# A change to a kernel

A Trainium2 kernel in raw Bass. Each change is traced through the code before it is run; then its result is given, and at the end why.

## The inputs

From the reference program:

~~~python
D_MODEL = 1024
BATCH = 1
SEQ = 256
DEPTH = 1
M_HEADS = 4
M_HEAD_DIM = 128
M_WIDTH = M_HEADS * M_HEAD_DIM
M_CONV = 4
M_CHUNK = 64
A_HEADS = 8
A_HEAD_DIM = 64
A_WIDTH = A_HEADS * A_HEAD_DIM
MOBA_BLOCK = 256
MOBA_TOPK = 3
Q_BLOCK = 64
ROPE_THETA = 10000.0
D_FF = ((8 * D_MODEL + 3 * 256 - 1) // (3 * 256)) * 256
N_MOD = 6
IN_SPLITS = (M_WIDTH, M_WIDTH, M_WIDTH, M_WIDTH, M_HEADS, M_HEADS, A_WIDTH, A_WIDTH, A_WIDTH, D_MODEL, D_MODEL)
D_IN = 4 * M_WIDTH + 2 * M_HEADS + 3 * A_WIDTH + 2 * D_MODEL
F_GATE_OFFSET = 4 * M_WIDTH + M_HEADS
RMS_EPS = 1e-6
POOL_WINDOWS = (2, 4, 8, 16)
N_POOL_GROUPS = len(POOL_WINDOWS)
POOL_GROUP_DIM = D_MODEL // 8
POOL_WIDTH = N_POOL_GROUPS * POOL_GROUP_DIM
SSD_WIDTH = D_MODEL
SSD_HEAD_DIM = 64
SSD_HEADS = SSD_WIDTH // SSD_HEAD_DIM
SSD_GROUPS = 2
HEADS_PER_GROUP = SSD_HEADS // SSD_GROUPS
SSD_STATE = 128
SSD_CONV = 4
SSD_CHUNK = 128
CONV_DIM = SSD_WIDTH + 2 * SSD_GROUPS * SSD_STATE
PEER_HEADS = 8
D_KEY = 256
def setup_inputs(seed=0):
    out = dict(first_inputs(seed))
    for name, value in second_inputs(seed + 1).items():
        if name != "x":
            out[name + "_2"] = value
    return out
def setup_inputs(seed=0):
    import zlib
    import numpy as np
    out = dict(_drawn_inputs(seed))
    spreads = {}
    factors = {'ada_b': 2.704,
     'norm1_g': 8.0,
     'norm2_g': 7.099,
     'conv_b': 64.0,
     'm_norm_g': 8.0,
     'norm_mix_2': 6.003,
     'norm_ffn_2': 22.064,
     'pool_b_2': 8.0,
     'pool_scale_2': 3.61,
     'conv_b_2': 21.836,
     'd_skip_2': 200.0,
     'ssd_norm_2': 36.118,
     'norm_final_2': 25.711}
    for name, (base, spread) in spreads.items():
        noise = np.random.default_rng([zlib.crc32(name.encode()), seed]).standard_normal(out[name].shape)
        drawn = base * np.exp(spread * noise) if base else spread * noise
        out[name] = jnp.asarray(drawn.astype(out[name].dtype))
    for name, factor in factors.items():
        out[name] = (out[name] * factor).astype(out[name].dtype)
    return out
~~~

## The kernel

This version passes the check below. Parts that the changes do not touch are left out, as marked.

~~~python
from contextlib import ExitStack, contextmanager
import concourse.bass as bass
from concourse import mybir
F32 = mybir.dt.float32
F32R = mybir.dt.float32r
I32 = mybir.dt.int32
U32 = mybir.dt.uint32
ALU = mybir.AluOpType
ACT = mybir.ActivationFunctionType
AX = mybir.AxisListType
P = 128
T = 256
NT = T // P
D = 1024
KC = D // P
MH, MD = 4, 128
# ... lines 17 to 22 left out
POOLS = (2, 4, 8, 16)
NPOOL = len(POOLS)
XBC = 12
MIXC = NPOOL + KC
# ... lines 27 to 47 left out
STREAM = (("gates", 1), ("tok", 16), ("feat", 28), ("proj", 8), ("wout", 8), ("gateup", 44), ("down", 22),
          ("dt", 1), ("win2", 24), ("wout2", 12), ("query", 16), ("expert_down", 128), ("expert_up", 128))
UNITS = sum(n for _, n in STREAM)
SLOTS = 4
HALF = 512
RING_A = (("ssq1", 1), ("mixers", 40), ("ssq2", 1), ("gate", 22),
          ("ssq_both", 1), ("win2_z", 8), ("ssd_decay", 20), ("x_scale", 1), ("ssq_ssd", 1), ("ssq_ffn", 1), ("query", 16),
          ("experts", 128), ("ssq_final", 1))
RING_D = (("gates", 1), ("tok", 8), ("qk", 8), ("gate_cols", 1), ("attn_scores", 8), ("m_decay", 4), ("m_scores", 4),
          ("m_out", 4), ("ymT", 4), ("proj", 16), ("wout", 8), ("up", 22), ("down", 4), ("dt", 1), ("xbc", 12), ("dt_cols", 1),
          ("xs_tok", 4), ("cb", 2), ("ssd", 8), ("pool", 4), ("wout2", 4), ("scores", 16), ("picksT", 3))
BANKS = 4
# ... lines 60 to 65 stand in the diff
def starts(stages):
    at, n = {}, 0
    for name, count in stages:
        at[name] = n
        n += count
    return at
A_AT, D_AT = starts(RING_A), starts(RING_D)
BESIDE_Z = {8: ("qkT", 0), 9: ("qkT", 2), 10: ("qkT", 4), 11: ("qkT", 6), 17: ("probsT", 0), 18: ("probsT", 2),
            19: ("probsT", 4), 20: ("probsT", 6), 21: ("attn", 0), 22: ("attn", 2)}
MIXER_BANKS = {}
for _u in range(2 * MH, Z_N):
    MIXER_BANKS["z", _u] = A_AT["mixers"] + len(MIXER_BANKS)
    if _u in BESIDE_Z:
        for _k in range(2):
            MIXER_BANKS[BESIDE_Z[_u][0], BESIDE_Z[_u][1] + _k] = A_AT["mixers"] + len(MIXER_BANKS)
# ... lines 81 to 84 left out
class Count:
    def __init__(self):
        self.n = 0
        self.loop = None
    def value(self, back=0):
        return self.n - back if self.loop is None else self.loop + (self.n - back)
@contextmanager
def repeat(eng, times, per):
    before = {c: c.n for c in per}
# ... lines 94 to 100 left out
class Own:
    def __init__(self, eng, sem):
        self.eng, self.sem, self.count = eng, sem, Count()
    def __call__(self, ins):
        ins.then_inc(self.sem, 1)
        self.count.n += 1
        self.eng.wait_ge(self.sem, self.count.value())
class Fill:
    def __init__(self, pe, psum, ready, drained):
        self.pe, self.psum, self.ready, self.drained, self.count = pe, psum, ready, drained, Count()
    def bank(self):
        n = self.count.n
        self.count.n += 1
        assert n >= BANKS or self.count.loop is None
        if n >= BANKS:
            self.pe.wait_ge(self.drained, self.count.value(BANKS))
        return self.psum[:, n % BANKS, :]
    def full(self, ins):
        ins.then_inc(self.ready, 1)
class Empty:
    def __init__(self, eng, psum, ready, drained):
        self.eng, self.psum, self.ready, self.drained, self.count = eng, psum, ready, drained, Count()
    def bank(self):
        n = self.count.n
        self.count.n += 1
        self.eng.wait_ge(self.ready, self.count.value())
        return self.psum[:, n % BANKS, :]
    def free(self, ins, settle=False):
        ins.then_inc(self.drained, 1)
        if settle:
            self.eng.wait_ge(self.drained, self.count.value())
def two_mixers_program(nc, x, c, c_2, pos, cols_in, bias_tok, pool_w, keys, ada, ada2, gates, tok, feat, proj,
                       wout, gateup, down, dt, win2, wout2, query, expert_down, expert_up, out):
    with ExitStack() as ctx:
        def sb(name, shape, dt=F32):
            return ctx.enter_context(nc.sbuf_tensor(name, shape, dt))
        sems = {}
        def sem(name):
            if name not in sems:
                sems[name] = ctx.enter_context(nc.semaphore(name))
            return sems[name]
        psA = ctx.enter_context(nc.psum_tensor("psA", [P, BANKS, 512], F32))
# ... lines 143 to 148 left out
        RAW, HI, LO, X_AT, M_AT, H_AT, ARENA = 0, 4096, 6144, 8192, 10240, 12288, 16384
# ... lines 150 to 152 left out
        xT = at_place("xT", X_AT, KC * T)[:, :].rearrange("p (k t) -> p k t", t=T)
        mT = at_place("mT", M_AT, KC * T)[:, :].rearrange("p (k t) -> p k t", t=T)
# ... lines 155 to 159 left out
        ones = sb("ones", [P, P])
# ... lines 161 to 163 left out
        mods = sb("mods", [P, 2, 48])
        scale_cols = sb("scale_cols", [P, 2, KC])
        eps = sb("eps", [P, 1])
        late = sb("late", [P, 2304])
        taken = [0]
        def part(tensor, at, *shape):
            n = 1
            for s in shape:
                n *= s
            v = tensor[:, at:at + n]
            names = "abcd"[:len(shape)]
            if len(shape) > 1:
                v = v.rearrange(f"p ({' '.join(names)}) -> p {' '.join(names)}",
                                **{k: s for k, s in zip(names[1:], shape[1:])})
            return v
# ... lines 179 to 186 left out
        ADA_SLOTS = 4
# ... lines 188 to 194 left out
        xn = temp(KC, T)
# ... lines 196 to 218 left out
        after = ADA_SLOTS * D + 2 * D
# ... lines 220 to 224 left out
        mixT = part(arena, at, MIXC, T)
# ... lines 226 to 232 left out
        xn2 = part(arena, at, KC, T)
# ... lines 234 to 247 left out
        mix_hi, mix_lo = split_in("mix", ADA_SLOTS * D + 4096, MIXC)
# ... lines 249 to 259 left out
        small = part(late, 2048, 256)
        m_cols = part(small, 0, 2, MH, NT)
        mx = part(small, 16, 16)
        nmx = part(small, 32, 16)
        sums = part(small, 48, 16)
        rsums = part(small, 64, 16)
        m_stat = part(small, 80, 5, NT * MH)
        s_cols = part(small, 128, 2, NT, SH)
        a_col = part(small, 192, 2)
        both_w = part(small, 208, KC, 2)
# ... lines 270 to 275 stand in the diff
        inv_diag = rms[:, :].rearrange("p (t n) -> p t n", t=NT)
        x_diag = rinv[:, :].rearrange("p (t n) -> p t n", t=NT)
        pos_i = sb("pos_i", [P, NT], I32)
        scores = part(arena, 28672, NT, 2 * QH, NK)
        eq = part(arena, 28672, TOPK, NT * QH, TOPK)
        iota_k = rms[:, P:2 * P]
# ... lines 282 to 295 left out
        GROUPS = 2
# ... lines 297 to 308 left out
        a_ready, a_drained = sem("a_ready"), sem("a_drained")
        d_ready, d_drained = sem("d_ready"), sem("d_drained")
        block = ctx.enter_context(nc.Block())
        @block.sync
        def _(sp):
            sp.dma_start(cols[:, :], cols_in[:, :]).then_inc(sem("cols_in"), 16)
            sp.dma_start(c_row[:, 0, :], c.broadcast_to([P, D])).then_inc(sem("c_in"), 16)
            units, adas = Count(), Count()
            def load(src):
                n = units.n
                units.n += 1
                if n >= SLOTS:
                    v = 2 * (n - SLOTS) + 2
                    sp.wait_ge(lo_ready, v if units.loop is None else units.loop * 2 + v)
                sp.dma_start(raw[:, n % SLOTS * 1024:(n % SLOTS + 1) * 1024], src).then_inc(raw_full[n % SLOTS], 16)
            def load_ada(src):
                n = adas.n
                adas.n += 1
                if n >= ADA_SLOTS:
                    sp.wait_ge(ada_used, adas.value(ADA_SLOTS))
                sp.dma_start(ada_ring[:, n % ADA_SLOTS, :], src).then_inc(ada_full[n % ADA_SLOTS], 16)
# ... lines 330 to 340 left out
            sp.dma_start(xT[:, :, :], x[:, :, :]).then_inc(sem("x_in"), 16)
# ... lines 342 to 347 left out
            sp.dma_start(pos_i[:, :], pos[:, :]).then_inc(sem("pos_in"), 16)
            sp.dma_start(b_tok, bias_tok.rearrange("a b -> () (a b)").broadcast_to([P, 2048]).rearrange(
                "p (a b) -> p a b", a=TOK_BLOCKS)).then_inc(sem("b_tok_in"), 16)
            sp.dma_start(c_row[:, 1, :], c_2.broadcast_to([P, D])).then_inc(sem("c_in"), 16)
# ... lines 352 to 365 left out
            stream(lambda u: down[u], 8, lambda u: ada[u + 40])
            stream(lambda u: down[u + 8], 8, lambda u: ada2[u + 30])
            for j in range(6):
                load(down[16 + j])
# ... lines 370 to 373 left out
            sp.wait_ge(d_drained, D_AT["down"] + 4)
            sp.dma_start(pool_wt, pool_w[:, :, :]).then_inc(sem("pool_w_in"), 16)
            sp.dma_start(keysT, keys[:, :, :]).then_inc(sem("keys_in"), 16)
            stream(lambda u: wout2[u], 12)
            for u in range(16):
                load(query[u])
                if u % 2 == 1:
# ... lines 381 to 389 stand in the diff
            own(nc.gpsimd.memset(ident[:, :], 0.0))
            own(nc.gpsimd.affine_select(out=ident[:, :], in_=ident[:, :], compare_op=ALU.not_equal, fill=1.0,
                                        base=0, pattern=[[-1, P]], channel_multiplier=1))
            own(nc.gpsimd.memset(mask_ts[:, :], 0.0))
            own(nc.gpsimd.memset(mask_st[:, :], 0.0))
# ... lines 395 to 398 left out
            nc.gpsimd.memset(ones[:, :], 1.0).then_inc(sem("consts"), 1)
            halves = Count()
            def lower_weights(n_units):
                for _ in range(2 * n_units):
                    n = halves.n
                    halves.n += 1
                    pool.wait_ge(hi_ready, halves.value())
                    s = n % SLOTS
# ... lines 407 to 415 stand in the diff
                    lower_weights(4)
        @block.scalar
        def _(act):
            A = Empty(act, psA, a_ready, a_drained)
            own = Own(act, sem("act_own"))
# ... lines 421 to 424 left out
            halves = Count()
# ... lines 426 to 428 left out
            def split_half():
# ... lines 430 to 433 left out
                if n % 2 == 0:
                    at = 16 * (n // 8 + 1)
                    act.wait_ge(raw_full[n // 2 % SLOTS], at if halves.loop is None else halves.loop * 2 + at)
                nc.scalar.copy(w_hi[:, n % SLOTS * HALF:(n % SLOTS + 1) * HALF],
                               raw[:, n % 8 * HALF:(n % 8 + 1) * HALF]).then_inc(hi_ready, 1)
# ... lines 439 to 464 stand in the diff
                    act.wait_ge(sem("xn_ready"), norm_modulated.n)
                    nc.scalar.activation(h_hi[:, j, :], sq[:, j, :], ACT.Identity, bias=shifts[:, j:j + 1],
                                         scale=1.0).then_inc(sem("h_hi"), 1)
            norm_modulated.n = 0
            split(1)
            act.wait_ge(sem("eps_set"), 1)
            norm_modulated("ssq1", xn, mods[:, 0, 0:KC], lambda k: (sem("x_in"), 16))
            def log1p_exp(k):
                n = MH if k == 0 else SH
                act.wait_ge(sem("row_abs"), k + 1)
                nc.scalar.activation(r_e[0:n, :], r_abs[0:n, :], ACT.Exp, scale=-1.0).then_inc(sem("row_exp"), 1)
                if k == 0:
                    split(1)
                act.wait_ge(sem("row_u"), k + 1)
                nc.scalar.activation(r_l[0:n, :], r_u[0:n, :], ACT.Ln).then_inc(sem("row_ln"), 1)
            split(2)
# ... lines 481 to 484 left out
            nc.scalar.activation(r_e[0:MH, :], r_t[0:MH, :], ACT.Exp, scale=-1.0).then_inc(sem("exp_m"), 1)
# ... lines 486 to 492 left out
            for j in range(2 * MH):
# ... lines 494 to 497 left out
                nc.scalar.activation(b[:, T:2 * T], b[:, 0:T], ACT.Identity,
                                     bias=col("b_feat", j)).then_inc(sem("qk_biased"), 1)
            def m_silu(first):
                for j in range(first, first + 4):
                    act.wait_ge(d_drained, D_AT["qk"] + j + 1)
                    nc.scalar.activation(convT[:, j, :], convT[:, j, :], ACT.Silu,
                                         bias=col("conv_b", j)).then_inc(sem("m_qk"), 1)
            def softmax_exp(first):
                act.wait_ge(sem("nmx"), first // 4 + 1)
# ... lines 507 to 512 left out
            def m_decay_exp(first):
                for h in range(first, first + 2):
                    act.wait_ge(sem("m_args"), h + 1)
                    for t in range(NT):
                        a = mw[:, h, 0:T] if t == 0 else mw[:, h, T:3 * P]
                        nc.scalar.activation(a, a, ACT.Exp, bias=m_cols[:, 0, h, t:t + 1]).then_inc(sem("m_w"), 1)
            def z_sigmoid(a, b):
                act.wait_ge(a_drained, MIXER_BANKS["z", b - 1] + 1)
                nc.scalar.activation(zT[:, a:b, :], zT[:, a:b, :], ACT.Sigmoid).then_inc(sem("sig_ready"), 1)
            def m_root():
                act.wait_ge(sem("m_ms"), 1)
                nc.scalar.activation(m_stat[:, 3, :], m_stat[:, 2, :], ACT.Sqrt, bias=eps[:, 0:1],
                                     scale=1.0 / MD).then_inc(sem("m_rms"), 1)
# ... lines 526 to 531 left out
            for u in range(8, Z_N):
                split_half()
                A.free(nc.scalar.activation(zT[:, u, :], A.bank()[:, 0:T], ACT.Identity,
                                            bias=col("b_feat", u)))
                if u in BESIDE_Z:
                    step, first = BESIDE_Z[u]
# ... lines 538 to 547 left out
                if u == 24:
                    act.wait_ge(a_drained, MIXER_BANKS["attn", 3] + 1)
# ... lines 550 to 552 left out
            for j in range(MH):
                act.wait_ge(d_drained, D_AT["ymT"] + j + 1)
# ... lines 555 to 557 left out
            def upper_m(j):
                act.wait_ge(sem("merged"), j + 1)
                nc.scalar.copy(h_hi[:, j, :], mT[:, j, :]).then_inc(sem("m_hi"), 1)
            for j in range(KC):
                split(1)
                if j >= 1:
# ... lines 564 to 571 stand in the diff
            def gate(j):
                split(2)
                A.free(nc.scalar.activation(fT[:, j, :], A.bank()[:, 0:T], ACT.Silu))
            next_stage()
            for j in range(2):
                gate(j)
            f_upper(0)
            with repeat(act, 5, {A.count: 4, halves: 16}) as i:
# ... lines 580 to 583 left out
            for at, n, src in ((0, T, mask_st[:, :]), (T, P, mask_st[:, 0:P])):
                nc.scalar.copy(mask_r[:, at:at + n], src).then_inc(sem("decay_consts"), 1)
            nc.scalar.copy(ident_r, ident[:, :]).then_inc(sem("decay_consts"), 1)
            for at in (0, P, 2 * P):
                nc.scalar.copy(u_rows[0:LOW_ROWS + SH, at:at + P],
                               mask_st[0:LOW_ROWS + SH, P:T]).then_inc(sem("decay_consts"), 1)
# ... lines 590 to 597 stand in the diff
            nc.scalar.activation(a_col[0:SH, 0:1], col("a_log", parts=SH), ACT.Exp).then_inc(sem("a_exp"), 1)
            log1p_exp(1)
            def xbc_silu(j):
                act.wait_ge(d_drained, D_AT["xbc"] + j + 1)
                nc.scalar.activation(xbcT[:, j, :], xbcT[:, j, :], ACT.Silu,
                                     bias=col("conv_b2", j)).then_inc(sem("xbc"), 1)
            split(8)
# ... lines 605 to 609 left out
            for j in range(2, XBC - 2, 2):
                split(1)
# ... lines 612 to 620 left out
            act.wait_ge(d_drained, D_AT["dt_cols"] + 1)
            for h in range(SH):
                if h % 2 == 0 and h // 2 < NPOOL:
                    A.free(nc.scalar.copy(z2T[:, Z2_POOL + h // 2, :], A.bank()[:, 0:T]))
                if h >= 4:
                    act.wait_ge(d_ready, D_AT["ssd"] + (h - 4) // 2 + 1)
                b = A.bank()
                nc.scalar.activation(ssd_w[:, h % 4, 0:T], b[:, 0:T], ACT.Exp, bias=s_cols[:, 0, 0, h:h + 1])
                A.free(nc.scalar.activation(ssd_w[:, h % 4, T:3 * P], b[:, T:3 * P], ACT.Exp,
                                            bias=s_cols[:, 0, 1, h:h + 1]))
                if h % 2 == 1 and h // 2 < NPOOL:
                    split(1)
            def upper_mix(j):
                nc.scalar.copy(mix_hi[:, j, :], mixT[:, j, :]).then_inc(sem("mix_hi"), 1)
            def upper_pool():
# ... lines 636 to 645 stand in the diff
                act.wait_ge(sem("ssd_normed"), j - NPOOL + 1)
# ... lines 647 to 654 stand in the diff
                b = A.bank()
                if j >= 4:
                    act.wait_ge(d_ready, D_AT["scores"] + j - 4 + 1)
                A.free(nc.scalar.copy(xn2[:, j % 4, :], b[:, 0:T]))
            act.wait_ge(d_drained, D_AT["scores"] + 2 * QH)
            next_stage()
            def activate(dst):
                split(1)
                A.free(nc.scalar.activation(dst, A.bank()[:, 0:T], ACT.Gelu))
            with repeat(act, EARLY // 4, {A.count: 4, halves: 8}) as i:
                for j in range(4):
                    activate(U[:, i * 4 + j, :])
                    nc.scalar.copy(U[:, i * 4 + (j + P - LATE), :], ones[:, :].unsqueeze(1).broadcast_to([P, 2, P]))
            with repeat(act, 2, {A.count: 4, halves: 8}) as i:
# ... lines 669 to 676 left out
            for j in range(P - LATE + EARLY, P, 2):
                nc.scalar.copy(arena[:, j * T:(j + 2) * T],
                               ones[:, :].unsqueeze(1).broadcast_to([P, 4, P])).then_inc(sem("last_ones"), 1)
# ... lines 680 to 693 left out
            act.wait_ge(a_drained, A_AT["experts"] + P)
# ... lines 695 to 701 left out
            for h in range(2):
                act.wait_ge(sem("y_banks"), 2 * h + 1)
                nc.scalar.copy(y_tok[:, 0, h * HALF:(h + 1) * HALF], psA[:, 2 * h, :]).then_inc(sem("y_first"), 1)
            squares(xT[:, :, :], U[:, 0:KC, :], lambda k: (sem("x_final"), k + 1))
            roots_of("ssq_final")
        @block.vector
        def _(dve):
            Dr = Empty(dve, psD, d_ready, d_drained)
# ... lines 710 to 712 left out
            V.memset(eps[:, :], EPS).then_inc(sem("eps_set"), 1)
# ... lines 714 to 717 left out
            def ada_block(which, j):
# ... lines 719 to 722 left out
                dve.wait_ge(ada_full[s], at if ada_n.loop is None else ada_n.loop * 4 + at)
                V.scalar_tensor_tensor(out=ada_ring[:, s, :], in0=ada_ring[:, s, :], scalar=1.0,
                                       in1=c_row[:, which, :], op0=ALU.mult, op1=ALU.mult,
                                       accum_out=mods[:, which, bass.ds(j, 1)]).then_inc(ada_used, 1)
            lows = Count()
# ... lines 728 to 734 left out
                                    ALU.subtract).then_inc(lo_ready, 1)
            def ada_bias(which, lo, hi, bias, blocks):
                dve.wait_ge(ada_used, blocks)
                own(V.tensor_tensor(mods[:, which, lo * KC:hi * KC], mods[:, which, lo * KC:hi * KC],
                                    col(bias, lo * KC, (hi - lo) * KC), ALU.add))
# ... lines 740 to 764 stand in the diff
                    if j < KC:
                        V.scalar_tensor_tensor(out=xn_[:, j, :], in0=xT[:, j, :], scalar=gain[:, j:j + 1],
                                               in1=inverse, op0=ALU.mult,
                                               op1=ALU.mult).then_inc(sem("xn_ready"), 1)
                    if j >= 1:
                        norm_modulated.n += 1
                        dve.wait_ge(sem("h_hi"), norm_modulated.n)
# ... lines 772 to 778 stand in the diff
            dve.wait_ge(sem("c_act"), 1)
            with repeat(dve, 3, {ada_n: 4}) as i:
                for j in range(4):
                    ada_block(0, i * 4 + j)
            inverse_1 = inverse_root("ssq1")
# ... lines 784 to 787 left out
            norm_modulated("ssq1", xn, scale_cols[:, 0, :], mods[:, 0, 0:KC])
            own(V.memset(r_s[0:SH, :], 0.0))
            b = Dr.bank()
            V.tensor_scalar(r_i[0:MH, :], b[0:MH, 0:T], col("b_i", parts=MH), None, ALU.add)
            Dr.free(V.tensor_scalar(r_f[0:MH, :], b[32:32 + MH, 0:T], col("b_f", parts=MH), None, ALU.add),
                    settle=True)
            def log1p_exp(k, n, beside=None):
# ... lines 795 to 797 left out
                V.tensor_scalar(r_u[0:n, :], r_e[0:n, :], 1.0, None, ALU.add).then_inc(sem("row_u"), 1)
# ... lines 799 to 814 left out
            V.tensor_tensor(r_t[R, :], r_abs[R, :], r_u[R, :], ALU.add).then_inc(sem("m_rows"), 1)
# ... lines 816 to 844 left out
            for t in range(NT):
# ... lines 846 to 853 left out
                V.tensor_tensor(halves[:, 1, :, :], turn[:, 0, 1, :, :], turn[:, 1, 0, :, :],
                                ALU.add).then_inc(sem("roped"), 1)
# ... lines 856 to 862 left out
            def conv_pair(j, dst, weights, at, biased=None):
# ... lines 864 to 870 left out
                for back in range(CONV):
                    for k in range(2):
# ... lines 873 to 875 left out
                        else:
                            dve.wait_ge(own.sem, own.count.value(1 if back < CONV - 1 else 1 - k))
                            ins = V.scalar_tensor_tensor(out=dst[:, j + k, back:T], in0=banks[k][:, 0:T - back],
# ... lines 879 to 892 left out
            dve.sem_inc(sem("m_cols"), 1)
# ... lines 894 to 905 left out
            for h in range(MH):
# ... lines 907 to 909 left out
                dve.sem_inc(sem("m_args"), 1)
# ... lines 911 to 935 left out
            dve.sem_inc(sem("m_ms"), 1)
# ... lines 937 to 945 left out
            dve.wait_ge(d_drained, D_AT["ymT"] + MH)
# ... lines 947 to 953 left out
            for j in range(KC):
                Dr.free(V.tensor_tensor(mT[:, j, :], Dr.bank()[:, 0:T], zT[:, Z_GA + j, :], ALU.mult))
                Dr.free(V.tensor_tensor(xn[:, j, :], Dr.bank()[:, 0:T], zT[:, Z_GB + j, :], ALU.mult), settle=True)
                V.tensor_tensor(mT[:, j, :], mT[:, j, :], xn[:, j, :], ALU.add).then_inc(sem("merged"), 1)
# ... lines 958 to 962 left out
            def residual(j, bank, gate_col):
                return V.scalar_tensor_tensor(out=xT[:, j, :], in0=bank, scalar=gate_col[:, j:j + 1],
                                              in1=xT[:, j, :], op0=ALU.mult, op1=ALU.add)
            def residual_all(gate_col):
                for k in range(BANKS):
# ... lines 968 to 978 stand in the diff
                    lower_weights()
            lower_weights()
            norm_modulated("ssq2", xn, scale_cols[:, 1, :], mods[:, 0, 3 * KC:4 * KC])
            both = both_w.rearrange("p k c -> p c k")
            own(V.memset(both[:, 0, :], 1.0))
            own(V.tensor_tensor(both[:, 1, :], col("normf", 0, KC), col("normf", 0, KC), ALU.mult))
            V.tensor_scalar(both[:, 1, :], both[:, 1, :], EPS, None, ALU.add).then_inc(sem("both_w"), 1)
# ... lines 986 to 988 left out
            def up_chunk(j, behind=True):
                b = Dr.bank()
                dve.wait_ge(a_drained, j + (A_AT["gate"] + 1))
                Dr.free(V.tensor_tensor(fT[:, j, :], b[:, 0:T], fT[:, j, :], ALU.mult))
# ... lines 993 to 1003 left out
            V.tensor_tensor(picks_r, ident[:, 0:SH], ident[:, LOW_ROWS:LOW_ROWS + SH],
                            ALU.add).then_inc(sem("decay_consts"), 1)
# ... lines 1006 to 1028 left out
            V.tensor_tensor_scan(r_u[S, :], r_t[S, :], r_s[S, :], 0.0, ALU.add, ALU.add).then_inc(sem("dt_rows"), 1)
# ... lines 1030 to 1054 left out
            def ssd_weights(j):
                g = j // (KC // SG)
                dve.wait_ge(a_drained, decay_bank(2 * j + 1) + 1)
# ... lines 1058 to 1060 left out
            def ssd_out(j):
                Dr.free(V.scalar_tensor_tensor(out=mixT[:, NPOOL + j, :], in0=xbcT[:, j, :], scalar=col("d_skip", j),
                                               in1=Dr.bank()[:, 0:T], op0=ALU.mult, op1=ALU.add), settle=True)
                V.tensor_tensor(mixT[:, NPOOL + j, :], mixT[:, NPOOL + j, :], z2T[:, Z2_Z + j, :],
                                ALU.mult).then_inc(sem("ssd_y"), 1)
            bufs = [pool_a, pool_b]
            def pool_sums(g):
                if g == 0:
                    dve.wait_ge(a_drained, pool_bank(NPOOL - 1) + 1)
# ... lines 1070 to 1091 left out
            for g in range(NPOOL):
                Dr.free(V.tensor_scalar(mixT[:, g, :], Dr.bank()[:, 0:T], col("pool_b", g), col("pool_scale", g),
                                        ALU.add, ALU.mult))
            def lower_mix(j):
                dve.wait_ge(sem("mix_hi"), j + 1)
                lower(mix_lo[:, j, :], mixT[:, j, :], mix_hi[:, j, :], "mix_lo")
            for j in range(NPOOL):
                lower_mix(j)
            inverse = inverse_root("ssq_ssd")
            for j in range(KC + 1):
                if j < KC:
                    y = mixT[:, NPOOL + j, :]
                    V.scalar_tensor_tensor(out=y, in0=y, scalar=col("ssd_norm", j), in1=inverse, op0=ALU.mult,
# ... lines 1105 to 1114 stand in the diff
                Dr.free(V.tensor_copy(scores[:, :, j, :], Dr.bank()[:, 0:NT * NK].rearrange("p (t n) -> p t n", t=NT)),
                        settle=j == 2 * QH - 1)
                if j % 2 == 0:
                    ada_block(1, j // 2 + 40)
            ada_bias(1, 5, 6, "ada_b2", 96)
            own(V.tensor_tensor_scan(iota_k, ones[:, :], mask_ts[:, 0:P], -1.0, ALU.add, ALU.max))
            def step(fn):
                for t in range(NT):
                    dve.wait_ge(own.sem, own.count.value(1))
                    dve.sem_inc(sem("top_steps"), 1)
                    fn(t).then_inc(own.sem, 1)
                    own.count.n += 1
            def top16(vals, ids, src, spare):
                step(lambda t: V.max(vals(t)[:, 0:8], src(t)))
                step(lambda t: V.max_index(ids(t)[:, 0:8], vals(t)[:, 0:8], src(t)))
# ... lines 1130 to 1146 left out
            dve.wait_ge(own.sem, own.count.value())
# ... lines 1148 to 1170 left out
            def one_hots(t):
# ... lines 1172 to 1175 left out
                first, second = hot[:, n % GROUPS, 0, :, :], hot[:, n % GROUPS, 1, :, :]
# ... lines 1177 to 1190 left out
            def multiply_late(j):
# ... lines 1192 to 1195 left out
                V.tensor_tensor(U[:, j, :], b[:, T:2 * T], U[:, j, :], ALU.mult).then_inc(a_drained, 1)
                dve.wait_ge(a_drained, late_n.value() + (A_AT["experts"] + P - LATE))
            one_hots(0)
            dve.wait_ge(a_drained, A_AT["experts"] + P - LATE)
# ... lines 1200 to 1229 left out
            for h in range(2):
                dve.wait_ge(sem("y_banks"), 2 * h + 2)
                V.tensor_copy(y_tok[:, 1, h * HALF:(h + 1) * HALF], psA[:, 2 * h + 1, :]).then_inc(sem("y_second"), 1)
            for k in range(BANKS):
# ... lines 1234 to 1236 left out
                residual(2 * k + 1, b[:, T:2 * T], mods[:, 1, 5 * KC:6 * KC]).then_inc(sem("x_final"), 1)
            scaled(mT, xT, col("norm_final", 0, KC), inverse_root("ssq_final"), "y_ready")
        @block.tensor
        def _(pe):
            A = Fill(pe, psA, a_ready, a_drained)
            Dr = Fill(pe, psD, d_ready, d_drained)
            mm = nc.tensor.matmul
            halves = Count()
            norms = Count()
# ... lines 1246 to 1256 left out
            def product(o, w, m, start, stop, opens=False):
                first = mm(o, w[0], m[0], start=start, stop=False, skip_group_check=True)
                if opens:
                    begun(first)
                mm(o, w[0], m[1], start=False, stop=False, skip_group_check=True)
                return mm(o, w[1], m[0], start=False, stop=stop, skip_group_check=True)
            def inverse_rows(o, diag, signal, n):
                for t in range(NT):
# ... lines 1265 to 1284 stand in the diff
                        pe.wait_ge(*ready(first + k))
                    done = product(b[:, 0:T], [part_[:, k * P:(k + 1) * P] for part_ in w],
                                   [part_[:, first + k, :] for part_ in rhs],
                                   start=first + k == 0, stop=last and k == 3, opens=k == 0)
                return done
            def unit(R, rhs, ready=None, beside=None):
                b = R.bank()
                for h in range(2):
                    done = half_blocks(b, half(), rhs, 4 * h, h == 1, ready)
                    if h == 1:
                        R.full(done)
                    if beside:
                        beside(h)
            def columns(R, n, rhs, second=None, ends=True, ready=None):
                per = 4 if second is None else 8
# ... lines 1300 to 1325 left out
            def row_blocks(n, rhs, ready, behind_first=None):
                banks = [Dr.bank() for _ in range(BANKS)]
                def one(k, first=False, last=False):
                    pe.wait_ge(*ready(k))
                    row_unit(banks, [part_[:, k, :] for part_ in rhs], first, last, Dr)
                one(0, first=True)
                if behind_first:
                    behind_first()
                turns, rest = divmod(n - 2, 4)
                with repeat(pe, turns, {halves: 8}) as i:
                    for j in range(4):
                        one(i * 4 + (j + 1))
                for j in range(rest):
                    one(turns * 4 + 1 + j)
                one(n - 1, last=True)
                stage_ends()
# ... lines 1342 to 1374 left out
            def attn_scores(h):
                pe.wait_ge(a_drained, MIXER_BANKS["qkT", 2 * (h // 2) + 1] + 1)
# ... lines 1377 to 1397 left out
            def attn_out(pr):
                b = A.bank()
                for z in range(2):
                    h = 2 * pr + z
                    pe.wait_ge(a_drained, MIXER_BANKS["probsT", h] + 1)
# ... lines 1403 to 1408 left out
            def m_out(h):
                pe.wait_ge(d_drained, D_AT["m_scores"] + h + 1)
# ... lines 1411 to 1424 left out
            for u in range(8, Z_N):
# ... lines 1426 to 1428 left out
                if u in BESIDE_Z:
                    step, first = BESIDE_Z[u]
                    for j in range(2):
                        in_ring_a[step](first + j)
                if u in in_ring_d:
                    step, first = in_ring_d[u]
                    for j in range(2):
                        step(first + j)
            stage_ends()
            with repeat(pe, 2, {halves: 8, Dr.count: 8}):
                for _ in range(8):
                    b = Dr.bank()
                    y = [part_[:, _ % 2 * 4:_ % 2 * 4 + 4, :] for part_ in (y_hi, y_lo)]
                    ready = (lambda k: (sem("y_lo"), 4 + k + 1)) if _ == 0 else None
# ... lines 1443 to 1453 stand in the diff
            def dt_cols():
                pe.wait_ge(sem("dt_rows"), 1)
                b = Dr.bank()
                for k, src in ((0, r_u), (1, r_i)):
                    for t in range(NT):
                        at = (k * NT + t) * SH
                        last = nc.tensor.transpose(b[:, at:at + SH], src[0:SH, t * P:(t + 1) * P],
                                                   ident[0:SH, 0:SH])
                Dr.full(last)
# ... lines 1463 to 1503 left out
            for j in range(KC + 1):
                if j < NPOOL:
                    unit(A, h_parts)
                    if j == NPOOL - 1:
# ... lines 1508 to 1511 left out
                if j == KC - 1:
                    A.full(inverse_rows(A.bank(), x_diag, "x_diag", 0))
                if j >= 1:
                    ssd_pair(j - 1)
            pe.wait_ge(sem("pool_w_in"), 16)
            for g in range(NPOOL):
                pe.wait_ge(sem("pooled"), g + 1)
# ... lines 1519 to 1525 stand in the diff
                pe.wait_ge(a_drained, A_AT["query"] + j + 1)
                b = Dr.bank()
                for t in range(NT):
                    last = mm(b[:, t * NK:(t + 1) * NK], xn2[:, j % 4, t * P:(t + 1) * P], keysT[:, j, :],
                              start=True, stop=True)
                Dr.full(last)
# ... lines 1532 to 1546 left out
            def spread(_):
# ... lines 1548 to 1554 left out
                pe.wait_ge(sem("one_hots"), at if groups.loop is None else groups.loop * (GROUP + 1) + at)
# ... lines 1556 to 1567 left out
            pe.wait_ge(a_drained, A_AT["experts"] + P)
# ... lines 1569 to 1594 left out
def kernel(**inputs):
# ... lines 1596 to 1607 left out
        for src, to in at:
# ... lines 1609 to 1619 left out
    down = a["expert_down_2"][0].reshape(P, P, KC, P)
    down = np.ascontiguousarray(down.transpose(1, 3, 2, 0)).reshape(P, P, D)
# ... lines 1622 to 1671 left out
~~~

## The check

Each version is built for the chip and then run in the instruction-level simulator with its race detector on. The run must end, and the outputs must be finite and agree with the reference within bounds. A version can fail by a data race, a semaphore race, a deadlock, NaN or inf, wrong values, a read of memory that it has not written, or a refusal by the build. The simulator fills memory that was never written with NaN and refuses most reads of bytes that still belong to an earlier tile.

## Change 1, to the kernel above

~~~diff
--- before.py
+++ after.py
@@ -60,6 +60,7 @@
 DVE_LOWERS = 128
 DVE_FIRST = 61
 DVE_LAST = 127
+MIX_FIRST = 152
 GROUP = 4
 GATE_BANKS = 3
 IOTA_BANK = 3
@@ -270,6 +271,7 @@
         roots = part(small, 224, 2, NT)
         inverses = part(small, 228, 2, NT)
         eps_both = part(small, 232, 1)
+        one_root = part(small, 233, 1)
         posf = part(small, 200, 2)
         rinv = sb("rinv", [P, T])
         rms = sb("rms", [P, T])
@@ -381,9 +383,10 @@
                     load_ada(ada2[u // 2 + 40])
             stream(lambda u: expert_down[u], 128)
             stream(lambda u: expert_up[:, u, :], 128)
-            sp.wait_ge(sem("y_ready"), KC)
-            sp.dma_start(out[:, :, :], mT[:, :, :]).then_inc(sem("out_stored"), 16)
-            sp.wait_ge(sem("out_stored"), 16)
+            for k in range(KC // 2):
+                sp.wait_ge(sem("y_ready"), 2 * k + 2)
+                sp.dma_start(out[:, 2 * k:2 * k + 2, :], mT[:, 2 * k:2 * k + 2, :]).then_inc(sem("out_stored"), 16)
+            sp.wait_ge(sem("out_stored"), 16 * (KC // 2))
         @block.gpsimd
         def _(pool):
             own = Own(pool, sem("pool_own"))
@@ -407,9 +410,17 @@
                     nc.gpsimd.tensor_tensor(w_lo[:, s * HALF:(s + 1) * HALF], raw[:, n % 8 * HALF:(n % 8 + 1) * HALF],
                                             w_hi[:, s * HALF:(s + 1) * HALF].bitcast(F32),
                                             ALU.subtract).then_inc(lo_ready, 1)
-            for first, n in ((0, DVE_FIRST), (DVE_LAST, UNITS - DVE_LOWERS - DVE_LAST)):
+            def sum_heads():
+                for k in range(1, KC // 2):
+                    pool.wait_ge(sem("y_squares"), k + 1)
+                    own(nc.gpsimd.tensor_tensor(xn2[:, 0:2, :], xn2[:, 0:2, :], xn2[:, 2 * k:2 * k + 2, :], ALU.add))
+                nc.gpsimd.tensor_tensor(xn2[:, 0, :], xn2[:, 0, :], xn2[:, 1, :], ALU.add).then_inc(sem("y_sums"), 1)
+            for first, n in ((0, DVE_FIRST), (DVE_LAST, MIX_FIRST + 2 - DVE_LAST),
+                             (MIX_FIRST + 2, UNITS - DVE_LOWERS - MIX_FIRST - 2)):
                 halves.n = 2 * first
-                if first:
+                if first == MIX_FIRST + 2:
+                    sum_heads()
+                elif first:
                     pool.wait_ge(lo_ready, halves.n)
                 lower_weights(n % 4)
                 with repeat(pool, n // 4, {halves: 8}):
@@ -439,26 +450,30 @@
             def split(n_units=1):
                 for _ in range(2 * n_units):
                     split_half()
-            def squares(src, sq, ready):
+            def table_of_roots():
+                nc.scalar.activation(one_root, eps[:, 0:1], ACT.Sqrt)
+            def square(src, sq, j, n, ready, signal):
+                act.wait_ge(*ready)
+                nc.scalar.activation(sq[:, j:j + n, :], src[:, j:j + n, :], ACT.Square,
+                                     scale=D ** -0.5).then_inc(sem(signal), 1)
+            def squares(src, sq, ready, signal="sq_ready"):
                 for k in range(KC // 2):
-                    act.wait_ge(*ready(k))
-                    nc.scalar.activation(sq[:, 2 * k:2 * k + 2, :], src[:, 2 * k:2 * k + 2, :], ACT.Square,
-                                         scale=D ** -0.5).then_inc(sem("sq_ready"), 1)
+                    square(src, sq, 2 * k, 2, ready(k), signal)
             def roots_of(name):
-                A.count.n += 1
-                act.wait_ge(a_ready, A_AT[name] + 1)
-                b = psA[:, A_AT[name] % BANKS, :]
                 if name == "ssq_both":
+                    A.count.n += 1
+                    act.wait_ge(a_ready, A_AT[name] + 1)
+                    b = psA[:, A_AT[name] % BANKS, :]
                     sums = b[:, 0:2 * NT].rearrange("p (t c) -> p c t", c=2)
                     nc.scalar.activation(roots[:, 0, :], sums[:, 0, :], ACT.Sqrt,
                                          bias=eps[:, 0:1]).then_inc(sem("x_roots"), 1)
                     nc.scalar.activation(roots[:, 1, :], sums[:, 1, :], ACT.Sqrt,
                                          bias=eps_both).then_inc(sem("roots"), 1)
                 else:
-                    nc.scalar.activation(roots[:, 0, :], b[:, 0:NT], ACT.Sqrt,
-                                         bias=eps[:, 0:1]).then_inc(sem("roots"), 1)
-            def norm_modulated(name, sq, shifts, ready):
-                squares(xT[:, :, :], sq, ready)
+                    A.free(nc.scalar.activation(rms[:, :], A.bank()[:, 0:T], ACT.Sqrt, bias=eps[:, 0:1]))
+            def norm_modulated(name, sq, shifts, ready=None):
+                if ready:
+                    squares(xT[:, :, :], sq, ready)
                 roots_of(name)
                 for j in range(KC):
                     norm_modulated.n += 1
@@ -564,8 +579,13 @@
                     upper_m(j - 1)
             upper_m(KC - 1)
             next_stage()
-            split(8)
-            norm_modulated("ssq2", xn, mods[:, 0, 3 * KC:4 * KC], lambda k: (d_drained, D_AT["wout"] + 2 * k + 2))
+            table_of_roots()
+            for j in range(KC):
+                if j < KC - 1:
+                    split(1)
+                square(xT[:, :, :], xn, j, 1, (d_drained, D_AT["wout"] + j + 1), "x_squared")
+            split(1)
+            norm_modulated("ssq2", xn, mods[:, 0, 3 * KC:4 * KC])
             def f_upper(j):
                 act.wait_ge(d_drained, j + (D_AT["up"] + 1))
                 nc.scalar.copy(f_hi[:, j, :], fT[:, j, :]).then_inc(sem("f_hi"), 1)
@@ -590,8 +610,11 @@
             next_stage()
             with repeat(act, 5, {halves: 8}):
                 split(4)
-            split(2)
-            norm_modulated("ssq_both", xn2, mods[:, 1, 0:KC], lambda k: (d_drained, D_AT["down"] + k + 1))
+            split(1)
+            table_of_roots()
+            squares(xT[:, :, :], xn2, lambda k: (d_drained, D_AT["down"] + k + 1))
+            split(1)
+            norm_modulated("ssq_both", xn2, mods[:, 1, 0:KC])
             next_stage()
             split(1)
             next_stage()
@@ -636,10 +659,11 @@
                 for j in range(NPOOL):
                     act.wait_ge(d_drained, D_AT["pool"] + j + 1)
                     upper_mix(j)
+            table_of_roots()
+            squares(mixT[:, NPOOL:MIXC, :], xn2, lambda k: (sem("ssd_y"), 2 * k + 2), "y_squares")
+            upper_pool()
             A.count.n += 1
-            squares(mixT[:, NPOOL:MIXC, :], xn2, lambda k: (sem("ssd_y"), 2 * k + 2))
-            upper_pool()
-            roots_of("ssq_ssd")
+            nc.scalar.activation(rms[:, :], A.bank()[:, 0:T], ACT.Sqrt, bias=eps[:, 0:1]).then_inc(sem("y_roots"), 1)
             next_stage()
             split(2)
             for j in range(NPOOL, MIXC):
@@ -647,8 +671,10 @@
                 upper_mix(j)
                 if j in (5, 7, 9):
                     split(1)
-            split(7)
-            norm_modulated("ssq_ffn", xn2, mods[:, 1, 3 * KC:4 * KC], lambda k: (d_drained, D_AT["wout2"] + k + 1))
+            split(6)
+            squares(xT[:, :, :], xn2, lambda k: (d_drained, D_AT["wout2"] + k + 1))
+            split(1)
+            norm_modulated("ssq_ffn", xn2, mods[:, 1, 3 * KC:4 * KC])
             next_stage()
             for j in range(2 * QH):
                 split(1)
@@ -740,25 +766,24 @@
             def gains(which, k, vec, name):
                 own(V.scalar_tensor_tensor(out=scale_cols[:, k, :], in0=mods[:, which, vec * KC:(vec + 1) * KC],
                                            scalar=1.0, in1=col(name, 0, KC), op0=ALU.add, op1=ALU.mult))
-            norms = Count()
             def diagonal(dst, root_cols, inverse_cols, signal):
                 own(V.reciprocal(inverse_cols, root_cols))
                 for t in range(NT):
                     V.tensor_scalar(dst[:, t, :], ident[:, :], inverse_cols[:, t:t + 1], None,
                                     ALU.mult).then_inc(sem(signal), 1)
             def inverse_root(name):
-                which = 1 if name == "ssq_both" else 0
-                norms.n += 1
-                dve.wait_ge(sem("roots"), norms.n)
-                diagonal(inv_diag, roots[:, which, :], inverses[:, which, :], "inv_diag")
-                dve.wait_ge(sem("inv_rows"), norms.n)
+                if name != "ssq_both":
+                    dve.wait_ge(*((sem("y_roots"), 1) if name == "ssq_ssd" else (a_drained, A_AT[name] + 1)))
+                    own(V.reciprocal(rinv[:, :], rms[:, :]))
+                    return rinv[:, :]
+                dve.wait_ge(sem("roots"), 1)
+                diagonal(inv_diag, roots[:, 1, :], inverses[:, 1, :], "inv_diag")
+                dve.wait_ge(sem("inv_rows"), 1)
                 return psA[:, A_AT[name] % BANKS, T:2 * T]
-            def scaled(dst, src, gain, inverse, signal, first=0):
+            def scaled(dst, src, gain, inverse, signal):
                 for j in range(KC):
                     V.scalar_tensor_tensor(out=dst[:, j, :], in0=src[:, j, :], scalar=gain[:, j:j + 1],
                                            in1=inverse, op0=ALU.mult, op1=ALU.mult).then_inc(sem(signal), 1)
-                dve.wait_ge(sem(signal), first + KC)
-                dve.sem_inc(a_drained, 1)
             def norm_modulated(name, xn_, gain, shift):
                 inverse = inverse_root(name) if name != "ssq1" else inverse_1
                 for j in range(KC + 1):
@@ -772,7 +797,8 @@
                         V.scalar_tensor_tensor(out=h_lo[:, j - 1, :], in0=xn_[:, j - 1, :],
                                                scalar=shift[:, j - 1:j], in1=h_hi[:, j - 1, :].bitcast(F32),
                                                op0=ALU.add, op1=ALU.subtract).then_inc(sem("h_lo"), 1)
-                dve.sem_inc(a_drained, 1)
+                if name == "ssq_both":
+                    dve.sem_inc(a_drained, 1)
             norm_modulated.n = 0
             def lower(dst, src, upper, signal):
                 V.tensor_tensor(dst, src, upper.bitcast(F32), ALU.subtract).then_inc(sem(signal), 1)
@@ -968,11 +994,17 @@
                     b = Dr.bank()
                     residual(2 * k, b[:, 0:T], gate_col)
                     Dr.free(residual(2 * k + 1, b[:, T:2 * T], gate_col), settle=True)
+            def add_square(j):
+                dve.wait_ge(sem("x_squared"), j + 1)
+                V.tensor_tensor(xn[:, 0, :], xn[:, 0, :], xn[:, j, :], ALU.add).then_inc(sem("x_added"), 1)
+                dve.wait_ge(sem("x_added"), j)
             for j in range(KC):
                 if j == 4:
                     ada_bias(0, 3, 5, "ada_b", 40)
                     gains(0, 1, 4, "norm2")
                 Dr.free(residual(j, Dr.bank()[:, 0:T], mods[:, 0, 2 * KC:3 * KC]), settle=True)
+                if j >= 2:
+                    add_square(j - 1)
                 if j == KC - 2:
                     lows.n = 2 * DVE_FIRST
                     dve.wait_ge(lo_ready, lows.n)
@@ -1105,10 +1137,10 @@
                                            op1=ALU.mult).then_inc(sem("ssd_normed"), 1)
                 if j >= 1:
                     lower_mix(NPOOL + j - 1)
-            dve.wait_ge(sem("ssd_normed"), KC)
-            dve.sem_inc(a_drained, 1)
             dve.wait_ge(a_ready, A_AT["x_scale"] + 1)
             scaled(xT, xT, col("normf", 0, KC), psA[:, A_AT["x_scale"] % BANKS, 0:T], "x_normed")
+            dve.wait_ge(sem("x_normed"), KC)
+            dve.sem_inc(a_drained, 2)
             residual_all(mods[:, 1, 2 * KC:3 * KC])
             norm_modulated("ssq_ffn", xn2, scale_cols[:, 1, :], mods[:, 1, 3 * KC:4 * KC])
             for j in range(2 * QH):
@@ -1265,20 +1297,25 @@
                     pe.wait_ge(sem(signal), n + t + 1)
                     last = mm(o[:, t * P:(t + 1) * P], ones[:, :], diag[:, t, :], start=True, stop=True)
                 return last
-            def ssq(src, weights=None):
+            def ssq(src):
                 b = A.bank()
-                n = 1 if weights is None else 2
+                for j in range(KC):
+                    if j % 2 == 0:
+                        norms.n += 1
+                        pe.wait_ge(sem("sq_ready"), norms.n)
+                    last = mm(b[:, 0:T], ones[:, :], src[:, j, :], start=j == 0, stop=j == KC - 1)
+                A.full(last)
+            def ssq_both(src, weights):
+                b = A.bank()
                 for j in range(KC):
                     if j % 2 == 0:
                         norms.n += 1
                         pe.wait_ge(sem("sq_ready"), norms.n)
                     for t in range(NT):
-                        last = mm(b[:, t * n:(t + 1) * n], src[:, j, t * P:(t + 1) * P],
-                                  ones[:, 0:1] if weights is None else weights[:, j, :],
+                        last = mm(b[:, 2 * t:2 * t + 2], src[:, j, t * P:(t + 1) * P], weights[:, j, :],
                                   start=j == 0 and t == 0, stop=j == KC - 1, skip_group_check=True)
                 A.full(last)
-                inverse_rows(b[:, T:2 * T], inv_diag, "inv_diag",
-                             NT * (norms.n // (KC // 2) - 1)).then_inc(sem("inv_rows"), 1)
+                inverse_rows(b[:, T:2 * T], inv_diag, "inv_diag", 0).then_inc(sem("inv_rows"), 1)
             def half_blocks(b, w, rhs, first, last, ready=None):
                 for k in range(4):
                     if ready is not None:
@@ -1443,11 +1480,15 @@
                     Dr.full(half_blocks(b, half(), y, 0, True, ready))
             stage_ends()
             columns(Dr, 8, h_parts, ready=lambda k: (sem("m_lo"), k + 1))
-            ssq(xn)
+            b = A.bank()
+            pe.wait_ge(sem("x_added"), KC - 2)
+            mm(b[:, 0:T], ones[:, :], xn[:, 0, :], start=True, stop=False)
+            pe.wait_ge(sem("x_squared"), KC)
+            A.full(mm(b[:, 0:T], ones[:, :], xn[:, KC - 1, :], start=False, stop=True))
             columns(A, 44, h_parts, Dr, ready=lambda k: (sem("h_lo"), KC + k + 1))
             row_blocks(FC, (f_hi, f_lo), lambda k: (sem("f_lo"), k + 1))
             pe.wait_ge(sem("both_w"), 1)
-            ssq(xn2, both_w)
+            ssq_both(xn2, both_w)
             unit(Dr, h_parts, lambda k: (sem("h_lo"), 2 * KC + k + 1))
             stage_ends()
             columns(Dr, XBC, h_parts, ends=False)
@@ -1519,7 +1560,11 @@
                 b = Dr.bank()
                 Dr.full(mm(b[:, 0:T], pool_wt[:, g, :], (pool_b, pool_a)[g % 2][:, g, 16:PADDED],
                            start=True, stop=True))
-            row_blocks(MIXC, (mix_hi, mix_lo), lambda k: (sem("mix_lo"), k + 1), lambda: ssq(xn2))
+            def ssq_heads():
+                b = A.bank()
+                pe.wait_ge(sem("y_sums"), 1)
+                A.full(mm(b[:, 0:T], ones[:, :], xn2[:, 0, :], start=True, stop=True))
+            row_blocks(MIXC, (mix_hi, mix_lo), lambda k: (sem("mix_lo"), k + 1), ssq_heads)
             ssq(xn2)
             pe.wait_ge(sem("keys_in"), 16)
             def key_scores(j):
~~~

### Trace

1. Hunks in order.
   - `MIX_FIRST = 152`.
   - `one_root` at column 233 of `small`.
   - The output is stored by four DMAs on `out_stored`.
   - Pool splits its second range and gains `sum_heads` (`xn2`, `y_squares`, `y_sums`).
   - ACT gains `table_of_roots` and `square`; `roots_of` writes `rms` and frees its bank.
   - The `ssq2` squares interleave with splits (`x_squared`). One split moves behind the squares at `ssq_both` and `ssq_ffn`. `ssq_ssd` signals `y_roots`.
   - DVE takes a reciprocal into `rinv`, loses several `sem_inc`s and a wait, gains `add_square` (`x_added`), and does one `sem_inc(a_drained, 2)`.
   - PE: `ssq` becomes a ones-matmul into `b[:, 0:T]`, `ssq_both` stays apart, and there are new blocks for `ssq2` and `ssq_ssd`.

2. Space. `eps_both` is column 232, `roots` 224-227, `inverses` 228-231. Column 233 is inside the 256 of `small` and overlaps no printed part. `one_root` is only written; its source `eps` was waited on by `eps_set`.

3. Stores. `y_ready` counts 1 per column. Waits of 2, 4, 6, 8 match slices 0:2 to 6:8. Four DMAs add 64, and only the full 64 is waited for, so sharing the semaphore exposes no partial count.

4. Pool ranges. The units sum to 436, less 128 is 308. The ranges are 61 from 0, 27 from 127 and 154 from 154; the end is 308. 27 is 3 + 6·4 and 154 is 2 + 38·4. Units before `wout2` are 45+8+8+44+22+1+24 = 152, as `MIX_FIRST` says.

5. Does `sum_heads` block the stage that feeds it? Pool lowers 152 and 153 first, and so needs their splits before ACT waits in `A.bank()` for the Sqrt that signals `y_roots`. ACT's lookahead is partly unseen. The base DVE code constrains it: after `wout` 6 DVE lowers from unit 61, and it lowers again after `wout` 7, both before the norm that ACT's first `gate` follows. If the default is one unit, as Pool's matching `lower_weights` form suggests, ACT has split 61 and 62 by then, a lead of two units, exactly the four half slots. With that lead 153 is split at the end of `win2`. PE's `one(0)` needs unit 152 and `mix_lo` 1; `upper_pool` supplies `mix_hi` before ACT reaches `A.bank()`. The chain moves.

6. The sum. Wait 2 covers `xn2[0:4]`, then 3 and 4 cover the rest. Each wide add is followed by the `own` wait, so the last add of columns 0 and 1 reads landed bytes, also across Q7 cores. All operands are SBUF, legal for GpSimd. PE waits `y_sums` 1, with eight columns summed. The scale `D ** -0.5` squared gives 1/1024.

7. `ssq2`. ACT trip 0: split, then `square(0)` after `D_AT["wout"] + 1`. DVE at j=2 runs `add_square(1)` with `x_squared` 2; it waits `x_added` 1. Middle, j=5: `add_square(4)` needs `x_squared` 5. Last, j=7: `add_square(6)` needs 7; `x_added` becomes 6. PE waits 6 for column 0 and 8 for column 7, so all eight squares are counted once. Start true then false on the same columns accumulates properly.

8. Can ACT's missing split at j=7 stall DVE? DVE at j=6 lowers unit 61. Under the two-unit lead the seven splits reach 61, so `square(7)` does not withhold it. Unit 62 is split after `square(7)` and before the norm, while DVE asks for it after residual 7. A lead of one unit would stall here, but would also have stalled the base code if the default is a unit. The body is omitted, so this closes by inference.

9. `ssq_both`: 21 splits precede the squares where `down` has 22 units. The lead puts the remaining one beyond `down`, so PE can finish. `wout2`: 2+3+6 = 11 of 12, the same argument. Could the earlier squares write `xn2` while PE reads the last `f_hi` chunk? Banks may be full before the final half ends; the `f` layout is left out, and the printed lines do not show overlap. For `mix_hi` the base `ssq_ssd` already needs `xn2`, `mixT` and `mix_hi` alive together.

10. `sq_ready` now has ssq1, both, ffn and final, 4 each; PE's `norms.n` advances only in `ssq` and `ssq_both`. `inv_diag` is used once with base 0, and `inv_rows` waits 1. The counts agree.

11. The drained ring. A offsets: ssq2 41, gate 42, ssq_both 64, x_scale 93, ssq_ssd 94, ssq_ffn 95, query 96, experts 112, final 240. ACT frees ssq1, 41, 95 and 240; DVE frees 64 once and 93 and 94 together by 2. Can ACT's free of 95 come before that 2? It needs `wout2` residuals, which follow `sem_inc(a_drained, 2)`. PE's bank for 95 needs only 92, and for 97 needs 94. No cycle. The `sem_inc` runs on the sequencer, but `x_normed` KC is waited first, closing the bank 1 reads; `y_roots` closes ACT's read of bank 2.

12. `roots_of` now uses `A.bank()`, so ACT's own count must match. Mixers are 20 z plus 20 beside, gates 22, decay 16+4, query 16. `x_scale` is skipped by `A.count.n += 1`. The late expert lines are omitted; `multiply_late` reads the second half of a bank, which fits ACT taking the first. The old code kept the count there too.

13. `rms` and `rinv` aliases. `x_diag` lives in `rinv`: PE's `inverse_rows(... "x_diag" ...)` is issued before `ssq_heads`; matmuls complete in order, and DVE overwrites `rinv` only after `y_roots`. `inv_diag` in `rms`: its PE reads precede the same bank 94 signal. `iota_k` is written after the ffn reciprocal was settled by `own`; ACT overwrites `rms` at the end after `x_final`, issued behind the DVE picks. Every new reader of `rinv` sits behind the reciprocal's `own` wait.

14. `xn` is overwritten by the norm only after `a_drained` 42, which follows PE's read. The in-place `mixT` scaling follows `y_roots`, hence all squares.

15. Weighing. No printed line gives a certain fault. The riskiest access is the `xn2[:, 0, :]` sum between ACT, Pool and PE, closed by `pe.wait_ge(sem("y_sums"), 1)`. What remains is the split lead, where a deadlock would show, and the unseen arena layout at `down`. The forecast is that the version passes.

Verdict before the run: it passes the check (chance of passing: 77 in 100).

### Result

The version passed the check. It also gave the right result on a Trainium2 chip.

## Why change 1 passed

A near version deadlocked:

~~~text
DeadlockException: Deadlock detected!
simulate(): machine quiescent with 20 timeline(s) still parked — deadlock:
  core 0 I-11280: parked on SemWait { wait: SyncWait { sync_type: semaphore, id: 109, ant_name: Some("lo_ready"), wait_mode: sem_ge_reg, wait_value: None, wait_reg: Some("SP_tmp_898") }, receive_overhead_ns: 0 }
  core 0 I-1241: parked on SemWait { wait: SyncWait { sync_type: semaphore, id: 108, ant_name: Some("hi_ready"), wait_mode: sem_ge_reg, wait_value: None, wait_reg: Some("Pool_tmp_1238") }, receive_overhead_ns: 35 }
[cut]
~~~

From that version to this one:

~~~diff
--- before.py
+++ after.py
@@ -664,5 +664,5 @@
             upper_pool()
             A.count.n += 1
-            roots_of("ssq_ssd")
+            nc.scalar.activation(rms[:, :], A.bank()[:, 0:T], ACT.Sqrt, bias=eps[:, 0:1]).then_inc(sem("y_roots"), 1)
             next_stage()
             split(2)
@@ -774,5 +774,5 @@
             def inverse_root(name):
                 if name != "ssq_both":
-                    dve.wait_ge(a_drained, A_AT[name] + 1)
+                    dve.wait_ge(*((sem("y_roots"), 1) if name == "ssq_ssd" else (a_drained, A_AT[name] + 1)))
                     own(V.reciprocal(rinv[:, :], rms[:, :]))
                     return rinv[:, :]
@@ -1141,5 +1141,5 @@
             scaled(xT, xT, col("normf", 0, KC), psA[:, A_AT["x_scale"] % BANKS, 0:T], "x_normed")
             dve.wait_ge(sem("x_normed"), KC)
-            dve.sem_inc(a_drained, 1)
+            dve.sem_inc(a_drained, 2)
             residual_all(mods[:, 1, 2 * KC:3 * KC])
             norm_modulated("ssq_ffn", xn2, scale_cols[:, 1, :], mods[:, 1, 3 * KC:4 * KC])
~~~

The fragile place is the drain count around `x_scale` (A ring 93) and `ssq_ssd` (94). Entries 0 to 92 give `a_drained` 93. Only DVE frees 93, after `scaled(xT, xT, ...)`, which follows the `ssq_ssd` normalisation.

In the near version ACT freed 94 through `roots_of`, so the count reached at most 94. DVE waited for `A_AT[name] + 1` = 95 before it could reach its own `dve.sem_inc(a_drained, 1)`. That is a wait on a later increment of the same queue. ACT then stays at `act.wait_ge(sem("ssd_normed"), ...)` and stops splitting. Likely that is why Pool is parked on `hi_ready` and SP on `lo_ready`; the printed part of the message shows no DVE wait.

Here ACT signals `y_roots` on the Sqrt itself, DVE waits `(sem("y_roots"), 1)`, and one `dve.sem_inc(a_drained, 2)` frees both banks. It comes after `dve.wait_ge(sem("x_normed"), KC)` and after the `y_roots` wait, so both reads are complete. PE's bank 97 asks for 94, which no longer can be met by 94 being freed ahead of 93. The deciding rule comes from the code: a count must be reachable without an increment that follows the wait in the waiter's own program.

The trace in hindsight. The forecast was right. Step 11 decided it: it placed 93 and 94 in the ring, gave both drains to the increment of 2, and tied them to `x_normed` and `y_roots`. It never asked why DVE waits on `y_roots` instead of `a_drained` 95, which is the near version's hang. Steps 5, 8 and 9 assumed a split lead from the left-out `next_stage` and `lower_weights` bodies. Step 12 guessed the late expert drains, and step 9 left the arena layout at `down` open. The pass settles the lead and ACT's bank count for this program, and the simulator met no race in that layout.

To carry over. When the drains of a shared counting semaphore move between engines, list who gives each increment below the awaited value, and check that none stands after the wait in the waiter's own program.
